# A change to a kernel

A Trainium2 kernel in raw Bass. Each change is traced through the code before it is run; then its result is given, and at the end why.

## The inputs

From the reference program:

~~~python
D_MODEL = 1024
BATCH = 1
SEQ = 128
DEPTH = 2
DEC_BATCH = 1
DEC_SEQ = 256
PAST_LEN = 128
GRID_W = 64
N_MIXERS = 2
N_RWKV_LAYERS = (DEPTH + 1) // 2
N_NA_LAYERS = DEPTH // 2
HEAD_DIM = 64
N_HEADS = D_MODEL // HEAD_DIM
DECAY_LORA = 64
ICLR_LORA = 64
GATE_LORA = 128
WIN_ROWS = 8
WIN_COLS = 16
N_GROUPS = 4
EXPERTS_PER_GROUP = 4
N_EXPERTS = N_GROUPS * EXPERTS_PER_GROUP
TOP_K_IN_GROUP = 2
D_EXPERT = 256
N_MOD = 6
NORM_EPS = 1e-6
GN_EPS = 64e-5
ATTN_BLOCK = 128
kernel_name = 'bidir_rwkv7_natten_hmoe_step'
~~~

The reference program's inputs, by name, type and shape:

~~~text
x_prompt: float32 [1, 128, 1024]
x_sample: float32 [1, 256, 1024]
c: float32 [1, 1024]
state_rwkv: float32 [1, 1, 2, 16, 64, 64]
cache_na_k: float32 [1, 1, 128, 16, 64]
cache_na_v: float32 [1, 1, 128, 16, 64]
c_ctx: float32 [1024]
norm_mix: float32 [2, 1024]
norm_ffn: float32 [2, 1024]
ada_w: float32 [2, 1024, 6144]
ada_b: float32 [2, 6144]
rwkv_mu: float32 [1, 6, 1024]
rwkv_w_r: float32 [1, 1024, 1024]
rwkv_w_k: float32 [1, 1024, 1024]
rwkv_w_v: float32 [1, 1024, 1024]
rwkv_w_o: float32 [1, 1024, 1024]
rwkv_w0: float32 [1, 2, 1024]
rwkv_w1: float32 [1, 2, 1024, 64]
rwkv_w2: float32 [1, 2, 64, 1024]
rwkv_a0: float32 [1, 2, 1024]
rwkv_a1: float32 [1, 2, 1024, 64]
rwkv_a2: float32 [1, 2, 64, 1024]
rwkv_g1: float32 [1, 1024, 128]
rwkv_g2: float32 [1, 128, 1024]
rwkv_k_k: float32 [1, 1024]
rwkv_k_a: float32 [1, 1024]
rwkv_r_k: float32 [1, 16, 64]
rwkv_lnx_g: float32 [1, 1024]
rwkv_lnx_b: float32 [1, 1024]
na_w_qkv: float32 [1, 1024, 3072]
na_w_o: float32 [1, 1024, 1024]
na_rpb: float32 [1, 16, 15, 31]
moe_w_grp: float32 [2, 1024, 4]
moe_b_grp: float32 [2, 4]
moe_w_exp: float32 [2, 1024, 16]
moe_b_exp: float32 [2, 16]
moe_w1: float32 [2, 16, 1024, 256]
moe_w3: float32 [2, 16, 1024, 256]
moe_w2: float32 [2, 16, 256, 1024]
final_norm: float32 [1024]
~~~

## The kernel

This version passes the check below. Parts that the changes do not touch are left out, as marked.

~~~python
from contextlib import ExitStack
import numpy as np
import concourse.bass as bass
from concourse import mybir
F32 = mybir.dt.float32
BF16 = mybir.dt.bfloat16
I32 = mybir.dt.int32
ALU = mybir.AluOpType
ACT = mybir.ActivationFunctionType
AX = mybir.AxisListType
P = 128
D = 1024
DC = D // P
CTX, LAT = 128, 256
T = CTX + LAT
NT = T // P
H, HD = 16, 64
NS = 6
PIECE = 2048
NE, DE = 16, 256
BT = 64
OVER = 2 * T // (BT + 1)
BLOCKS = NE + OVER
PAIRS = (BLOCKS + 1) // 2
THRESHOLDS = T // BT - 1
NOWHERE = 1 << 20
PAIR = [(0, 1), (2, 3)] + [(4 + j, NE + j) for j in range(OVER)] + [(NE - 1,)]
# ... lines 28 to 35 left out
V_NMIX, V_NFFN, V_FIN, V_C, V_CCTX, V_MU, V_KK, V_KA, V_RK = 0, 16, 32, 40, 48, 56, 104, 112, 120
# ... lines 37 to 39 left out
S_Y, S_PF, S_PB, S_AF, S_AB, S_R, S_K, S_V, S_NKK = range(9)
# ... lines 41 to 58 left out
    earlier = s[:, None] < s[None, :]
# ... lines 60 to 90 left out
class Kernel:
    def __init__(self, nc, a, ctx):
# ... lines 93 to 100 left out
        self.ws = sb("ws", [P, 2 * 4864])
        self.ident = sb("ident", [P, P])
# ... lines 103 to 122 left out
        self.psum = ctx.enter_context(nc.psum_tensor("psum", [P, 8, 512], F32))
        self.side = [self.slab[:, i, D:D + PIECE] for i in (S_PB, S_AF, S_K, S_V, S_NKK, S_PF)]
        self.side_in = nc.alloc_semaphore(name="side_in")
        self.ring_in = [nc.alloc_semaphore(name=f"ring_in{i}") for i in range(NS)]
# ... lines 127 to 130 left out
    def sem(self, name):
        self.phase_sems.append(self.nc.alloc_semaphore(name=name))
        return self.phase_sems[-1]
    def block(self):
        def run(body):
            with self.nc.Block() as block:
                body(block)
            self.nc.clear_and_free_semaphores(self.phase_sems)
            self.nc.all_engine_barrier()
            self.phase_sems = []
        return run
    def act3(self, s):
        return self.slab[:, s, 0:DC * T].rearrange("p (c t) -> p c t", c=DC)
    def tok3(self, s):
        return self.slab[:, s, 0:NT * D].rearrange("p (n d) -> p n d", n=NT)
# ... lines 146 to 189 left out
def load_piece(k, eng, n, first=0):
    if n >= len(k.plan) or k.plan[n] is None:
        return
    slot, before = n % NS, n - NS
    while before >= first and k.plan[before] is None and before not in k.used:
        before -= NS
    if before >= first and before in k.used:
        sem, value = k.used[before]
        eng.wait_ge(sem, value)
    for dst, src in k.plan[n](slot):
        eng.dma_start(dst, src).then_inc(k.ring_in[slot], 16)
def load_side(k, eng, layer, pieces):
    for i in pieces:
        name, e = (("moe_w1", "moe_w3", "moe_w2")[i // 2], PAIR[SIDE][i % 2])
        eng.dma_start(k.side[i], k.a[name][layer][e].rearrange("(p c) n -> p (c n)", p=P)).then_inc(k.side_in, 16)
def take_piece(k, eng, n):
    eng.wait_ge(k.ring_in[n % NS], k.arrival[n])
    return k.ring[:, n % NS, :]
def prefetch(k, eng, first, last):
    for n in range(first + NS, last + NS):
        load_piece(k, eng, n, first)
# ... lines 211 to 215 left out
def phase_inputs(k):
# ... lines 217 to 229 left out
    def _(block):
        @block.sync
        def _(sp):
            sp.dma_start(k.ident[:], a["c_ident"]).then_inc(consts_in, 16)
            for n, at, m in rvecs[0:5]:
                sp.dma_start(rows[0][at:at + m, :], flat(a[n])).then_inc(vec_in, 16)
            for n in range(pieces):
                load_piece(k, sp, n)
# ... lines 238 to 258 left out
        def _(pool):
            nc.gpsimd.memset(k.silu_c[:, :, 2:32], 0.0).then_inc(sig_c, 1)
            nc.gpsimd.memset(k.eps[:], EPS).then_inc(sig_c, 1)
            pool.wait_ge(masks_in, 96)
            nc.gpsimd.tensor_copy(k.causal[:].rearrange("p d k t -> p (d k t)"), masks[:, 0:4 * P]).then_inc(sig_c, 1)
            nc.gpsimd.tensor_copy(k.level[:].rearrange("p d l t -> p (d l t)"), masks[:, 4 * P:]).then_inc(sig_c, 1)
# ... lines 265 to 282 left out
        def _(dve):
            dve.wait_ge(vec_t, 1)
            nc.vector.tensor_copy(k.vec[:], vp).then_inc(vec_ok, 1)
            dve.wait_ge(vec_ok, 1)
            nc.vector.tensor_scalar(k.omka[:], k.vec[:, V_KA:V_KA + 8], -1.0, 1.0, ALU.mult, ALU.add).then_inc(x_half, 1)
            dve.wait_ge(x_t, 8)
            nc.vector.tensor_copy(x3[:, 0:4, :], k.psum[:, 0:4, 0:T]).then_inc(x_half, 1)
# ... lines 290 to 295 left out
class Norm:
    ACT_PART, POOL_PART, DVE_PART = (0, 2, 4, 6), (1, 3, 5), (7,)
    SQ = 5000
    def __init__(self, k, name, x_slab, h_slab, tmp_slab, v_gain, mod_at, banks):
        self.k, self.mod_at = k, mod_at
        names = ("squared", "added", "summed", "rooted", "inverted", "spread", "scaled", "gained", "moved")
        (self.squared, self.added, self.summed, self.rooted, self.inverted, self.spread, self.scaled, self.gained, self.moved) = (
            k.sem(f"{name}_{n}") for n in names)
# ... lines 304 to 307 left out
        self.total, self.sq = k.ws[:, at:at + T], [k.ws[:, at + T * (i + 1):at + T * (i + 2)] for i in range(2)]
# ... lines 309 to 312 left out
    def square(self, act, c):
# ... lines 314 to 316 left out
        self.k.nc.scalar.activation(dst, self.x[:, c, :], ACT.Square).then_inc(self.squared, 1)
    def add(self, dve, c):
        dve.wait_ge(self.squared, c + 1)
        if c > 1:
            dve.wait_ge(self.added, c - 1)
        self.k.nc.vector.tensor_tensor(self.total, self.total, self.sq[c % 2], ALU.add).then_inc(self.added, 1)
    def mean_of_total(self, pe, sums=DC - 1):
# ... lines 324 to 327 left out
        last.then_inc(self.summed, 1)
    def mean_of(self, c, squares):
        for n in range(NT):
            last = self.k.nc.tensor.matmul(self.ms[:, n:n + 1], squares[:, P * n:P * n + P], self.k.mean[:, 0:1],
                                           start=c == 0 and n == 0, stop=c == DC - 1 and n == NT - 1)
        last.then_inc(self.summed, 1)
    def warm_root(self):
        self.k.nc.scalar.activation(self.warm, self.k.eps[:], ACT.Sqrt).then_inc(self.moved, 1)
    def take_root(self, act, sums):
        act.wait_ge(self.summed, sums)
        self.k.nc.scalar.activation(self.root, self.ms, ACT.Sqrt, bias=self.k.eps[:]).then_inc(self.rooted, 1)
    def invert(self, dve):
        dve.wait_ge(self.rooted, 1)
        self.k.nc.vector.reciprocal(self.inverse, self.root).then_inc(self.inverted, 1)
    def broadcast(self, pe):
        pe.wait_ge(self.inverted, 1)
        for n in range(NT):
            last = self.k.nc.tensor.matmul(self.rstd[:, P * n:P * n + P], self.inverse[:, n:n + 1].to_broadcast([P, P]), self.k.ident[:],
                                           start=True, stop=True)
        last.then_inc(self.spread, 1)
    def scale(self, dve):
        dve.wait_ge(self.spread, 1)
        for c in range(DC):
            self.k.nc.vector.tensor_tensor(self.tmp[:, c, :], self.x[:, c, :], self.rstd, ALU.mult).then_inc(self.scaled, 1)
    def gains(self):
        at = self.mod_at + DC
        self.k.nc.vector.scalar_tensor_tensor(self.gs, self.k.mod[:, at:at + DC, :], 1.0,
                                              self.gain.unsqueeze(2).to_broadcast([P, DC, 2]), ALU.add, ALU.mult).then_inc(self.gained, 1)
    def shift_act(self, act, part):
        act.wait_ge(self.gained, 1)
        for c in part:
            act.wait_ge(self.scaled, c + 1)
            for s, (t0, t1) in enumerate(((0, CTX), (CTX, T))):
                self.k.nc.scalar.activation(self.h[:, c, t0:t1], self.tmp[:, c, t0:t1], ACT.Identity,
                                            bias=self.k.mod[:, self.mod_at + c, s:s + 1], scale=self.gs[:, c, s:s + 1]).then_inc(self.moved, 1)
    def shift_on(self, eng, ops, part):
        eng.wait_ge(self.gained, 1)
        for c in part:
            eng.wait_ge(self.scaled, c + 1)
            for s, (t0, t1) in enumerate(((0, CTX), (CTX, T))):
                ops.tensor_scalar(self.h[:, c, t0:t1], self.tmp[:, c, t0:t1], self.gs[:, c, s:s + 1],
                                  self.k.mod[:, self.mod_at + c, s:s + 1], ALU.mult, ALU.add).then_inc(self.moved, 1)
    def scale_final(self, dve):
        dve.wait_ge(self.spread, 1)
# ... lines 372 to 374 left out
def phase_ada(k):
    nc = k.nc
    first = k.taken
# ... lines 378 to 381 left out
    norm = Norm(k, "mix0", S_Y, S_PF, S_NKK, V_NMIX, 0, (2, 3))
    squares = k.act3(S_AF)
    @k.block()
    def _(block):
# ... lines 386 to 403 left out
        def _(sp):
            prefetch(k, sp, first, first + DC - 2)
        @block.scalar
        def _(act):
            norm.warm_root()
            for g in range(4):
                nc.scalar.activation(squares[:, 2 * g:2 * g + 2, :], norm.x[:, 2 * g:2 * g + 2, :], ACT.Square).then_inc(norm.squared, 1)
            norm.take_root(act, 1)
            act.wait_ge(multiplied, DC)
            nc.scalar.copy(rows, k.psum[:, 0, :]).then_inc(copied, 1)
            norm.shift_act(act, (0, 1, 2))
        @block.gpsimd
        def _(pool):
            norm.shift_on(pool, nc.gpsimd, (3, 4))
        @block.vector
        def _(dve):
            for i, m in enumerate((4, 2)):
                dve.wait_ge(norm.squared, 4) if i == 0 else dve.wait_ge(norm.added, 1)
                nc.vector.tensor_tensor(squares[:, 0:m, :], squares[:, 0:m, :], squares[:, m:2 * m, :], ALU.add).then_inc(norm.added, 1)
            dve.wait_ge(norm.added, 2)
            nc.vector.tensor_tensor(norm.total, squares[:, 0, :], squares[:, 1, :], ALU.add).then_inc(norm.added, 1)
# ... lines 425 to 428 left out
            nc.vector.tensor_tensor(k.mod[:, 0:16, :].rearrange("p (g t) s -> p g t s", g=4), acc,
                                    bias.unsqueeze(3).to_broadcast([P, 4, 4, 2]), ALU.add).then_inc(added, 1)
# ... lines 431 to 433 left out
def phase_rwkv_project(k):
    nc = k.nc
    first = k.taken
# ... lines 437 to 444 left out
    zeros, zero_ok, zero_out = k.slab[:, S_NKK, 0:512], k.sem("zero_ok"), k.sem("zero_out")
# ... lines 446 to 449 left out
    def _(block):
        @block.vector
        def _(dve):
# ... lines 453 to 458 left out
            for g in range(2):
                nc.vector.scalar_tensor_tensor(dx[:, 4 * g:4 * g + 4, :], dx[:, 4 * g:4 * g + 4, :], 0.5,
                                               h[:, 4 * g:4 * g + 4, :], ALU.mult, ALU.subtract).then_inc(step, 1)
# ... lines 462 to 508 left out
        def _(sp):
            for n in range(first + NS - 2, first + NS):
                load_piece(k, sp, n, n)
            prefetch(k, sp, first, first + 14)
        @block.gpsimd
        def _(pool):
            nc.gpsimd.memset(zeros, 0.0).then_inc(zero_ok, 1)
# ... lines 516 to 521 stand in the diff
                                  zeros.rearrange("p (u t) -> p u t", u=4)).then_inc(zero_out, 16)
            act.wait_ge(proj, 1)
            nc.scalar.activation(t1, bank(0)[:, 0:T], ACT.Tanh).then_inc(read_out, 1)
            act.wait_ge(proj, 2)
# ... lines 526 to 532 left out
                    nc.scalar.copy(dst[:, c, :], bank(o)[:, 0:T]).then_inc(read_out, 1)
                    o += 1
            for j in range(4):
                for n in range(NT):
# ... lines 537 to 543 stand in the diff
    k.taken += 1
    names = ("z_done", "z_read", "consts2_in", "scanned", "kk_scaled", "kk_squared", "kk_summed", "kk_copied", "kk_rooted",
             "kk_floored", "kk_inverse", "cast_done", "nkk_ok", "state_in", "state_turned", "state_ok", "edges_ok", "mid_ok",
# ... lines 547 to 552 left out
    norm2, norm, inverse = (k.ws[0:H, 2200 + T * i:2200 + T * i + T] for i in range(3))
    mid = [k.ws[:, 3356 + 24 * d:3356 + 24 * d + 24] for d in range(2)]
    state = k.ws[0:HD, 3410:3410 + 2 * D]
    k3, kk, sq = k.act3(S_K), k.act3(S_NKK), k.act3(S_AF)
    rates = k.p4(S_Y)
# ... lines 558 to 560 left out
    def _(block):
        @block.tensor
        def _(pe):
# ... lines 564 to 577 left out
            for c in range(DC):
                pe.wait_ge(kk_squared, c + 1)
                last = nc.tensor.matmul(k.psum[0:H, 6, 0:T], k.headsum[:, c, :], sq[:, c, :], start=c == 0, stop=c == DC - 1)
# ... lines 581 to 596 left out
        def _(sp):
            sp.dma_start(reset, k.a["c_reset"]).then_inc(consts2, 16)
            sp.dma_start(k.ws[0:H, 1160:1160 + D], k.a["c_headcast"]).then_inc(consts2, 16)
            sp.dma_start(state.rearrange("i (e h j) -> i e h j", e=2, h=H),
                         k.a["state_rwkv"][0, 0].rearrange("e h i j -> i e h j")).then_inc(state_in, 16)
            for i in range(4):
                load_ada(k, sp, i)
            prefetch(k, sp, first, first + 1)
        @block.scalar
        def _(act):
# ... lines 607 to 614 left out
            for c in range(DC):
                act.wait_ge(kk_scaled, c + 1)
                nc.scalar.activation(sq[:, c, :], kk[:, c, :], ACT.Square).then_inc(kk_squared, 1)
# ... lines 618 to 632 left out
        def _(dve):
# ... lines 634 to 643 left out
            for d in range(2):
# ... lines 645 to 648 left out
                nc.vector.tensor_tensor(p, p, mid[d].unsqueeze(2).to_broadcast([P, DC * NT, P + 1]), ALU.subtract).then_inc(centred, 1)
# ... lines 650 to 657 left out
            for d, (e, n) in enumerate(((k.ep0, 1), (k.epe, 2))):
                nc.vector.tensor_tensor(k.s0t[:, d, :, :], k.psum[:, d, :].rearrange("p (c i) -> p c i", c=DC),
                                        e[:, d, :, n:n + 1].to_broadcast([P, DC, HD]), ALU.mult).then_inc(state_ok, 1)
# ... lines 661 to 663 left out
ADA = [(0, j) for j in range(4, 12)] + [(1, j) for j in range(12)]
ADA_SLOTS = (5, 0, 1, 2)
def load_ada(k, eng, i):
    n, half = divmod(i, 2)
    layer, j = ADA[n]
    src = k.a["ada_w"][layer].rearrange("(c p) n -> p c n", p=P)[:, 4 * half:4 * half + 4, 512 * j:512 * j + 512]
    eng.dma_start(k.ring[:, ADA_SLOTS[i % 4], :].rearrange("p (c n) -> p c n", c=4), src).then_inc(k.ada_in[i % 4], 16)
def phase_scan(k):
# ... lines 672 to 690 left out
    ROUNDS = [(step, q) for step in range(3) for q in range(4)]
    LAST = ROUNDS[-1]
# ... lines 693 to 745 left out
    def _(block):
# ... lines 747 to 932 left out
        def _(act):
# ... lines 934 to 959 left out
            def mod_copy(r):
                for n, o in blocks(r):
                    layer, j = ADA[n]
# ... lines 963 to 1004 left out
        def _(dve):
# ... lines 1006 to 1048 left out
            for step, q in ROUNDS:
# ... lines 1050 to 1058 left out
                for i, l in enumerate(LEVELS):
                    for d, b in enumerate(D2):
# ... lines 1061 to 1063 left out
                        nc.vector.tensor_tensor(b.t1.rearrange("p u (b m) -> p u b m", m=1 << l), src,
                                                mask.unsqueeze(1).to_broadcast([P, 4, 64 >> l, 1 << l]), ALU.mult).then_inc(t_ok[d], 1)
# ... lines 1066 to 1110 left out
        def _(pool):
# ... lines 1112 to 1116 left out
            def solve(r):
                pool.wait_ge(small_in, 32 * r + 32)
                pool.wait_ge(rest_ok[0], 2 * r + 2)
                for j in range(1, 15):
# ... lines 1121 to 1124 left out
                    nc.gpsimd.tensor_tensor(scratch[:, 0:n, 0:j], small[:, j + 1:16, j:j + 1].to_broadcast([64, n, j]),
                                            small[:, j:j + 1, 0:j].to_broadcast([64, n, j]), ALU.mult).then_inc(solved, 1)
# ... lines 1127 to 1146 left out
            for step, q in ROUNDS:
                odd = q % 2
                r = 4 * step + q
                for d, b in enumerate(D2):
                    n = TILE[step][d]
                    pool.wait_ge(y_ok[d], 2 * r + 2)
                    nc.gpsimd.tensor_copy(b.v.rearrange("p c e n -> p (c e n)"),
                                          k.tok3(S_V)[:, n, bass.ds(256 * q, 256)]).then_inc(staged[d], 1)
# ... lines 1155 to 1229 left out
def phase_rwkv_out(k):
    nc = k.nc
    first = k.taken
# ... lines 1233 to 1243 left out
    y, sq, tb = k.act3(S_Y), k.act3(S_PF), k.act3(S_PB)
    norm, router_in = Norm(k, "ffn0", S_AB, S_Y, S_PF, V_NFFN, 24, (3, 4)), k.sem("ffn0_router_in")
    af, ab, r3, k3, v3, xt, x = (k.act3(S_AF), k.act3(S_AB), k.act3(S_R), k.act3(S_K), k.tok3(S_V), k.tok3(S_NKK), k.act3(S_AB))
    @k.block()
    def _(block):
# ... lines 1249 to 1323 left out
        def _(pool):
            for g in range(4):
                nc.gpsimd.tensor_tensor(tb[:, 2 * g:2 * g + 2, :], af[:, 2 * g:2 * g + 2, :], ab[:, 2 * g:2 * g + 2, :], ALU.add).then_inc(rates_sum, 1)
            norm.shift_on(pool, nc.gpsimd, Norm.POOL_PART)
        @block.scalar
        def _(act):
            for c in range(DC):
                act.wait_ge(less_mean, c + 1)
                nc.scalar.activation(sq[:, c, :], y[:, c, :], ACT.Square).then_inc(y_squared, 1)
# ... lines 1333 to 1351 left out
        def _(dve):
# ... lines 1353 to 1394 left out
            norm.shift_on(dve, nc.vector, Norm.DVE_PART)
def load_router(k, layer, eng, sem):
# ... lines 1397 to 1399 left out
    for n, lo, hi in (("grp", 0, 4), ("exp", 4, 20)):
        eng.dma_start(w[:, :, lo:hi], a["moe_w_" + n][layer].rearrange("(c p) n -> p c n", p=P)).then_inc(sem, 16)
        eng.dma_start(bias[:, lo:hi], a["moe_b_" + n][layer].partition_broadcast(P)).then_inc(sem, 16)
    eng.dma_start(k.ws[:, 180:192], a["c_order"]).then_inc(sem, 16)
    eng.dma_start(k.ws[:, 1024:1024 + P + 2 * NT + THRESHOLDS + 2 * PAIRS], a["c_count"]).then_inc(sem, 16)
def phase_router(k, layer, h_slab):
# ... lines 1406 to 1408 left out
    (padded, part_done, part_ok, logit_done, logit_ok, step, group, exps, rows_turned, rows_read, rows_out,
     chosen, ranked, rank_ok, placed, listed, top_ok) = (k.sem(f"router{layer}_{n}") for n in names)
    h, rows = k.act3(h_slab), k.tok3(S_R)
# ... lines 1412 to 1418 left out
    listed_as = k.ws[:, 1024 + P + 2 * NT + THRESHOLDS:1024 + P + 2 * NT + THRESHOLDS + 2 * PAIRS]
    at = [192]
    def buf(*shape):
        n = int(np.prod(shape))
        v = k.ws[:, at[0]:at[0] + n]
        at[0] += n
        names = "abcd"[:len(shape)]
        return v if len(shape) == 1 else v.rearrange(f"p ({' '.join(names)}) -> p {' '.join(names)}",
                                                     **dict(zip(names, shape)))
    G5 = NG + 1
    lg, gexp, gsum = buf(NT, 20), buf(NT, 4), buf(NT)
    m1, m2, top = (buf(NT * G5) for _ in range(3))
    d1, d2, d3, mark, one1, one2, both4 = (buf(NT * G5, EPG) for _ in range(7))
    m2_g, m2_of, e2, den = buf(NT, NG), buf(NT), buf(NT), buf(NT)
    at[0] = 1200
# ... lines 1434 to 1444 stand in the diff
    five = lg.rearrange("p n (g j) -> p (n g) j", g=G5)
    rel, one_g = (v.rearrange("p (n g) j -> p n g j", n=NT)[:, :, 0, :] for v in (d1, one1))
    in_group = [v.rearrange("p (n g) j -> p n g j", n=NT)[:, :, 1:G5, :] for v in (one1, one2)]
    def wide(v, n=4):
        return v.unsqueeze(2).to_broadcast([P, v.shape[1], n])
    @k.block()
    def _(block):
        @block.sync
        def _(sp):
            load_side(k, sp, layer, range(5, 6))
            for n in range(NT):
                sp.wait_ge(rows_read, 2 * n + 2)
                sp.dma_start(a["h_rows"][P * n:P * n + P, :], rows[:, n, :]).then_inc(rows_out, 16)
            sp.wait_ge(rows_out, 16 * NT)
        @block.tensor
        def _(pe):
            def turn_rows(i):
# ... lines 1462 to 1464 left out
                for c in range(4):
                    last = nc.tensor.transpose(k.psum[:, 3 + i % 4, P * c:P * c + P], h[:, 4 * g + c, P * n:P * n + P], k.ident[:])
# ... lines 1467 to 1481 left out
            for n in range(NT):
                for m in range(n + 1):
                    nc.tensor.matmul(k.psum[:, 7, NE * n:NE * n + NE], k.causal[:, 0, 0, :] if m == n else ones,
# ... lines 1485 to 1495 left out
        def _(act):
            for i in range(2 * NT):
                act.wait_ge(rows_turned, i + 1)
                nc.scalar.copy(rows[:, i // 2, :].rearrange("t (c p) -> t p c", c=DC)[:, 64 * (i % 2):64 * (i % 2) + 64, :],
                               k.psum[:, 3 + i % 4, :].rearrange("t (p c) -> t p c", c=DC)).then_inc(rows_read, 1)
            act.wait_ge(group, 1)
            nc.scalar.activation(gexp, rel, ACT.Exp).then_inc(exps, 1)
            act.wait_ge(top_ok, 1)
            nc.scalar.activation(e2, m2_of, ACT.Exp).then_inc(exps, 1)
        @block.gpsimd
        def _(pool):
            nc.gpsimd.memset(w[:, :, 20:32], 0.0).then_inc(padded, 1)
            nc.gpsimd.memset(ones, 1.0).then_inc(chosen, 1)
            nc.gpsimd.memset(minus, -1.0).then_inc(padded, 1)
            nc.gpsimd.memset(over[:, 0:1], 0.0).then_inc(padded, 1)
        @block.vector
        def _(dve):
# ... lines 1513 to 1524 left out
            nc.vector.tensor_tensor(lg, k.psum[:, 1, 0:NT * 20].rearrange("p (n j) -> p n j", n=NT),
                                    bias.unsqueeze(1).to_broadcast([P, NT, 20]), ALU.add).then_inc(logit_ok, 1)
            dve.wait_ge(logit_ok, 1)
            then(nc.vector.tensor_reduce(m1, five, AX.X, ALU.max))
            nc.vector.tensor_tensor(d1, five, wide(m1), ALU.subtract).then_inc(group, 1)
# ... lines 1530 to 1542 left out
            total, rank = k.psum[:, 7, 3 * NE:4 * NE], k.psum[:, 7, 0:NT * NE].rearrange("p (n e) -> p n e", n=NT)
            dve.wait_ge(padded, 3)
            then(nc.vector.tensor_tensor(beyond, total.unsqueeze(2).to_broadcast([P, NE, THRESHOLDS]),
                                         bound.unsqueeze(1).to_broadcast([P, NE, THRESHOLDS]), ALU.is_gt))
            then(nc.vector.tensor_reduce(over[:, 1:1 + NE], beyond, AX.X, ALU.add))
            then(nc.vector.tensor_tensor_scan(off, over[:, 0:NE], minus, float(NE), ALU.add, ALU.add))
            then(nc.vector.tensor_copy(whole, rank))
            then(nc.vector.tensor_scalar(whole, whole, BT.bit_length() - 1, None, ALU.logical_shift_right))
            then(nc.vector.scalar_tensor_tensor(pos, whole, -float(BT), rank, ALU.mult, ALU.add))
            then(nc.vector.scalar_tensor_tensor(blk, whole, 1.0, off.unsqueeze(1).to_broadcast([P, NT, NE]), ALU.mult, ALU.add))
            then(nc.vector.scalar_tensor_tensor(blk, rank, float(BT), blk, ALU.is_ge, ALU.mult))
            then(nc.vector.tensor_tensor(blk, blk, count[:, 0:NE].unsqueeze(1).to_broadcast([P, NT, NE]), ALU.add))
            for i, src in enumerate((pos, blk)):
                then(nc.vector.tensor_tensor(prod[:, i], pick.rearrange("p k n e -> p k (n e)"),
                                             src.rearrange("p n e -> p (n e)").unsqueeze(1).to_broadcast([P, 2, NT * NE]), ALU.mult))
            nc.vector.tensor_reduce(where.rearrange("p s m -> p (s m)"), prod.rearrange("p s k (n e) -> p (s k n) e", e=NE),
                                    AX.X, ALU.add).then_inc(rank_ok, 1)
            dve.wait_ge(rank_ok, 1)
            then(nc.vector.tensor_tensor(in_blk, listed_as.unsqueeze(1).to_broadcast([P, 2 * NT, 2 * PAIRS]),
                                         where[:, 1].unsqueeze(2).to_broadcast([P, 2 * NT, 2 * PAIRS]), ALU.is_equal))
            nc.vector.tensor_tensor(in_blk, in_blk, row_id.unsqueeze(2).to_broadcast([P, 2 * NT, 2 * PAIRS]), ALU.mult).then_inc(placed, 1)
            nc.vector.tensor_tensor(in_pos, count[:, 0:BT].unsqueeze(1).to_broadcast([P, 2 * NT, BT]),
                                    where[:, 0].unsqueeze(2).to_broadcast([P, 2 * NT, BT]), ALU.is_equal).then_inc(placed, 1)
            then(nc.vector.tensor_tensor(m2_g, m2.rearrange("p (n g) -> p n g", n=NT)[:, :, 1:G5], one_g, ALU.mult))
            nc.vector.tensor_reduce(m2_of, m2_g, AX.X, ALU.add).then_inc(top_ok, 1)
            then(nc.vector.scalar_tensor_tensor(over_at, off, 1.0 - NE, count[:, 0:NE], ALU.add, ALU.add))
            then(nc.vector.tensor_tensor(flags, count[:, 0:OVER].unsqueeze(2).to_broadcast([P, OVER, NE]),
                                         over_at.unsqueeze(1).to_broadcast([P, OVER, NE]), ALU.is_ge))
            then(nc.vector.tensor_reduce(found, flags, AX.X, ALU.add))
            then(nc.vector.tensor_reduce(total_over, over[:, 1:1 + NE], AX.X, ALU.add))
            dve.wait_ge(listed, 1)
            rows_at = k.psum[:, 2, 0:PAIRS]
            then(nc.vector.tensor_scalar(missing, rows_at, 0.5, float(NOWHERE), ALU.is_lt, ALU.mult))
            then(nc.vector.tensor_scalar(second, rows_at, T + 0.5, -float(T), ALU.is_ge, ALU.mult))
# ... lines 1577 to 1579 left out
            then(nc.vector.tensor_scalar(unused, count[:, 0:OVER], total_over, float(NOWHERE), ALU.is_ge, ALU.mult))
            then(nc.vector.scalar_tensor_tensor(found, found, float(P), unused, ALU.mult, ALU.add))
            then(nc.vector.tensor_scalar(k.overflow_rows, found, row_id[:, 0:1], NE * P * layer - P - 1.0, ALU.add, ALU.add))
            dve.wait_ge(exps, 2)
            then(nc.vector.tensor_reduce(gsum, gexp, AX.X, ALU.add))
            then(nc.vector.scalar_tensor_tensor(den, e2, 1.0, gsum, ALU.add, ALU.mult))
# ... lines 1586 to 1593 stand in the diff
    k.taken += len(ringed)
    names = ("gathered0", "gathered1", "y_out0", "y_out1", "turned", "turn_read", "h_done", "silu_ok", "hid_ok", "flipped", "flip_ok",
             "y_done", "y_half0", "y_half1")
# ... lines 1597 to 1602 stand in the diff
    ys = [k.slab[:, i, 2 * D:3 * D] for i in (S_Y, S_R)]
    silu, hid, turned_hid = ([k.ws[:, at + 256 * i:at + 256 * i + 256] for i in range(2)] for at in (2048, 3072, 4096))
    def groups(s):
        return range(len(PAIR[s]))
    def parts(s):
        return BT * len(PAIR[s])
    def h_bank(s, kind):
        return 7 if kind else 2 + s % 2
    def side_at(s, kind, g):
        return 2 * kind + g if s == SIDE else 3 * (s % 2) + kind
    side_used = {}
    def taken(pe, s, kind, g):
        if (s, kind, g) in ringed:
            return take_piece(k, pe, first + ringed.index((s, kind, g)))
        i = side_at(s, kind, g)
        if s == SIDE:
            pe.wait_ge(k.side_in, 16 * NS * (layer + 1))
# ... lines 1620 to 1622 left out
    def spent(s, kind, g, event):
        if (s, kind, g) in ringed:
            k.used[first + ringed.index((s, kind, g))] = event
        else:
            side_used[s, side_at(s, kind, g)] = event
    @k.block()
    def _(block):
        @block.tensor
        def _(pe):
            def turn(s):
# ... lines 1633 to 1636 left out
                for c in range(DC):
                    last = nc.tensor.transpose(k.psum[:, c // 4, P * (c % 4):P * (c % 4) + n],
                                               rows[s % 2][0:n, P * c:P * c + P], k.ident[0:n, 0:n])
                last.then_inc(turned, 1)
            def inner(s):
                pe.wait_ge(turn_read, 2 * s + 2)
                for kind in range(2):
                    if kind and s:
                        pe.wait_ge(hid_ok, s)
                    w = [piece_cols(taken(pe, s, kind, g)) for g in groups(s)]
                    for c in range(DC):
                        for g in groups(s):
                            last = nc.tensor.matmul(k.psum[BT * g:BT * g + BT, h_bank(s, kind), 0:DE],
                                                    cols_[s % 2][:, c, BT * g:BT * g + BT], w[g][:, c, :],
                                                    start=c == 0, stop=c == DC - 1)
                    last.then_inc(h_done, 1)
                    for g in groups(s):
                        spent(s, kind, g, (h_done, 2 * s + kind + 1))
            def flip(s):
                n = parts(s)
                pe.wait_ge(hid_ok, s + 1)
                if s:
                    pe.wait_ge(flip_ok, s)
                for f in range(2):
                    at = 256 * (s % 2) + P * f
                    last = nc.tensor.transpose(k.psum[:, 4, at:at + n], hid[s % 2][0:n, P * f:P * f + P], k.ident[0:n, 0:n])
                last.then_inc(flipped, 1)
            def outer(s):
                w = [taken(pe, s, 2, g).rearrange("p (f n) -> p f n", f=2) for g in groups(s)]
                pe.wait_ge(flip_ok, s + 1)
                if s:
                    pe.wait_ge(y_half0, s)
                    pe.wait_ge(y_half1, s)
                for half in range(2):
                    for f in range(2):
                        for g in groups(s):
                            last = nc.tensor.matmul(k.psum[BT * g:BT * g + BT, 5 + half, :],
                                                    turned_hid[s % 2][:, P * f + BT * g:P * f + BT * g + BT],
                                                    w[g][:, f, 512 * half:512 * half + 512], start=f == 0, stop=f == 1)
# ... lines 1676 to 1681 stand in the diff
                if s + 1 < PAIRS:
# ... lines 1683 to 1691 stand in the diff
                n = parts(s)
                if s >= 2:
                    pool.wait_ge(turned, s - 1)
# ... lines 1695 to 1697 left out
            def put(s):
                n = parts(s)
                pool.wait_ge(y_half0, s + 1)
                pool.wait_ge(y_half1, s + 1)
                nc.gpsimd.indirect_dma_start(a["y_rows"], bass.IndirectOffsetOnAxis(ap=k.block_rows[0:n, s:s + 1], axis=0),
                                             ys[s % 2][0:n, :], None, bounds_check=2 * T - 1, oob_is_err=False).then_inc(y_out[s % 2], 16)
            def overflow(s):
                for kind in range(3):
                    i = side_at(s, kind, 1)
                    pool.wait_ge(*side_used[max(s - 2, SIDE), i])
                    table = a[("moe_w1", "moe_w3", "moe_w2")[kind]].rearrange("l e (p c) n -> (l e p) (c n)", p=P)
                    j = PAIR[s][1] - NE
                    nc.gpsimd.indirect_dma_start(k.side[i], None, table,
                                                 bass.IndirectOffsetOnAxis(ap=k.overflow_rows[:, j:j + 1], axis=0),
                                                 bounds_check=2 * NE * P - 1, oob_is_err=False).then_inc(over_in[i], 16)
            gather(0)
            gather(1)
            for s in range(PAIRS):
                if s:
                    put(s - 1)
                if s + 2 < PAIRS:
# ... lines 1719 to 1727 stand in the diff
                n = parts(s)
                act.wait_ge(turned, s + 1)
                if s >= 2:
# ... lines 1731 to 1735 left out
            for s in range(PAIRS):
                n = parts(s)
                act.wait_ge(h_done, 2 * s + 1)
                if s >= 2:
                    act.wait_ge(hid_ok, s - 1)
                nc.scalar.activation(silu[s % 2][0:n], k.psum[0:n, h_bank(s, 0), 0:DE], ACT.Silu).then_inc(silu_ok, 1)
                if s + 1 < PAIRS:
                    turn_out(s + 1)
                act.wait_ge(y_done, 2 * s + 1)
# ... lines 1745 to 1752 stand in the diff
                dve.wait_ge(h_done, 2 * s + 2)
                if s >= 2:
                    dve.wait_ge(flipped, s - 1)
                nc.vector.tensor_tensor(hid[s % 2][0:n].rearrange("s (f q) -> s q f", f=2), silu[s % 2][0:n].rearrange("s (q f) -> s q f", f=2),
                                        k.psum[0:n, h_bank(s, 1), 0:DE].rearrange("s (q f) -> s q f", f=2), ALU.mult).then_inc(hid_ok, 1)
# ... lines 1758 to 1760 left out
                nc.vector.tensor_copy(turned_hid[s % 2].rearrange("q (f s) -> q f s", f=2)[:, :, 0:n],
                                      k.psum[:, 4, 256 * (s % 2):256 * (s % 2) + 256].rearrange("q (f s) -> q f s", f=2)[:, :, 0:n]).then_inc(flip_ok, 1)
                dve.wait_ge(y_done, 2 * s + 2)
# ... lines 1764 to 1830 stand in the diff
    first = k.taken
    k.taken += 12
    proj, read_out, kt_done, kt_ok, stored = (k.sem("qkv_" + n) for n in ("done", "read", "kt_done", "kt_ok", "stored"))
# ... lines 1834 to 1837 left out
    h, q3, k3, v3 = k.act3(S_Y), k.act3(S_PF), k.act3(S_PB), k.tok3(S_V)
# ... lines 1839 to 1842 left out
    slabs = k.slab[:, S_R:S_K + 1, :].rearrange("p s n -> p (s n)")
# ... lines 1844 to 1849 left out
    def _(block):
# ... lines 1851 to 1877 left out
        def _(sp):
            sp.dma_start(k_tok, a["cache_na_k"][0, 0].rearrange("t h d -> t (h d)")).then_inc(ctx_in, 16)
            sp.dma_start(v_tok, a["cache_na_v"][0, 0].rearrange("t h d -> t (h d)")).then_inc(ctx_in, 16)
            prefetch(k, sp, first, first + 12)
            sp.wait_ge(kt_ok, 1)
            sp.dma_start(a["new_k"][0, 0].rearrange("t h d -> t (h d)"), new_k).then_inc(stored, 16)
            sp.wait_ge(read_out, 28)
            sp.dma_start(a["new_v"][0, 0].rearrange("t h d -> t (h d)"), v3[:, 0, :]).then_inc(stored, 16)
            sp.wait_ge(stored, 32)
# ... lines 1887 to 1911 left out
        def _(dve):
            nc.vector.memset(k.ws[0:H, 1024:1024 + 15 * P], 0.0).then_inc(padded, 1)
            dve.wait_ge(kt_done, 1)
            nc.vector.tensor_copy(new_k.rearrange("p (b n) -> p b n", b=2), k.psum[:, 6:8, :]).then_inc(kt_ok, 1)
            dve.wait_ge(bias_in, 192)
            dve.wait_ge(cap_in, 16)
            for g in range(4):
                part = bias[:, 4 * g:4 * g + 4].rearrange("p h e n -> p (h e) n")
                nc.vector.tensor_tensor(part, part, cap.unsqueeze(1).to_broadcast([P, 24, GRID]), ALU.min).then_inc(capped, 1)
            dve.wait_ge(kc_done, 1)
            nc.vector.tensor_copy(kc.rearrange("p c t -> p (c t)").rearrange("p (b n) -> p b n", b=2), k.psum[:, 6:8, :]).then_inc(kc_ok, 1)
def phase_attention(k):
# ... lines 1924 to 1954 left out
    def _(block):
# ... lines 1956 to 2059 left out
        def _(dve):
# ... lines 2061 to 2087 left out
            def put(c):
                dve.wait_ge(o_done, c + 1)
                o = k.psum[:, 6 + c % 2, :]
                nc.vector.tensor_copy(ot[:, c, CTX:T].rearrange("p (r n) -> p r n", n=GRID),
                                      o[:, 0:LAT].rearrange("p (r n) -> p r n", n=GRID)[:, :, ::-1]).then_inc(o_ok, 1)
                nc.vector.tensor_copy(ot[:, c, 0:CTX], o[:, LAT:LK]).then_inc(o_ok, 1)
# ... lines 2094 to 2105 left out
def phase_na_out(k):
    nc = k.nc
    first = k.taken
# ... lines 2109 to 2111 left out
    norm, router_in = Norm(k, "ffn1", S_AB, S_Y, S_PF, V_NFFN + 8, 72, (0, 1)), k.sem("ffn1_router_in")
# ... lines 2113 to 2129 left out
        def _(sp):
            load_router(k, 1, sp, router_in)
            load_side(k, sp, 1, range(5))
            for n in (first + 10, first + 11):
                load_piece(k, sp, n, n)
            for n in range(first + 6, first + 10):
                load_piece(k, sp, n, first)
            sp.wait_ge(router_in, 112)
        @block.scalar
        def _(act):
            norm.warm_root()
            for m in range(DC):
                act.wait_ge(added, 2 * m + 2)
                norm.square(act, m)
            norm.take_root(act, 1)
            norm.shift_act(act, Norm.ACT_PART)
        @block.gpsimd
        def _(pool):
            norm.shift_on(pool, nc.gpsimd, Norm.POOL_PART)
# ... lines 2149 to 2160 left out
def phase_store(k, y_slab, out_slab):
    nc = k.nc
    turned, read_out, stored = (k.sem("store_" + n) for n in ("turned", "read", "stored"))
    y, out = k.act3(y_slab), k.tok3(out_slab)
    @k.block()
    def _(block):
        @block.tensor
        def _(pe):
            for n in range(NT):
                for g in range(2):
                    for c in range(4):
                        last = nc.tensor.transpose(k.psum[:, 2 * n + g, P * c:P * c + P], y[:, 4 * g + c, P * n:P * n + P], k.ident[:])
                    last.then_inc(turned, 1)
        @block.vector
        def _(dve):
            for n in range(NT):
                for g in range(2):
                    dve.wait_ge(turned, 2 * n + g + 1)
                    nc.vector.tensor_copy(out[:, n, 512 * g:512 * g + 512], k.psum[:, 2 * n + g, :]).then_inc(read_out, 1)
        @block.sync
        def _(sp):
            for n in range(NT):
                sp.wait_ge(read_out, 2 * n + 2)
                dst = k.a["y_prompt"][0] if n == 0 else k.a["y_sample"][0, P * (n - 1):P * n, :]
                sp.dma_start(dst, out[:, n, :]).then_inc(stored, 16)
            sp.wait_ge(stored, 48)
# ... lines 2187 to 2193 left out
def program(nc, a, ctx):
    k = Kernel(nc, a, ctx)
    add_pieces(k)
    steps = [
        lambda: phase_inputs(k),
        lambda: phase_ada(k),
        lambda: phase_rwkv_project(k),
        lambda: phase_rwkv_rates(k),
# ... lines 2202 to 2215 stand in the diff
        s()
    return k
def kernel(**inputs):
# ... lines 2219 to 2223 left out
    for n, x in {**given, **constants()}.items():
        arrays[n] = x
        a[n] = nc.dram_tensor(n, x.shape, F32, kind="ExternalInput").ap()
    for n, shape in OUTPUTS:
        a[n] = nc.dram_tensor(n, shape, F32, kind="ExternalOutput").ap()
    a["h_rows"] = nc.dram_tensor("h_rows", (T, D), F32, kind="Internal").ap()
    a["y_rows"] = nc.dram_tensor("y_rows", (2 * T, D), F32, kind="Internal").ap()
    a["scratch"] = nc.dram_tensor("scratch", (H, 15, P), F32, kind="Internal").ap()
    a["bands"] = nc.dram_tensor("bands", (2, 4 * 8320), F32, kind="Internal").ap()
    a["inverses"] = nc.dram_tensor("inverses", (2, 2, 4 * 16512), F32, kind="Internal").ap()
    with ExitStack() as ctx:
        program(nc, a, ctx)
    got = run_bass_kernel_spmd(nc, [arrays], core_ids=[0]).results[0]
    return tuple(got[n] for n, _ in OUTPUTS)
~~~

## The check

Each version is built for the chip and then run in the instruction-level simulator with its race detector on. The run must end, and the outputs must be finite and agree with the reference within bounds. A version can fail by a data race, a semaphore race, a deadlock, NaN or inf, wrong values, a read of memory that it has not written, or a refusal by the build. The simulator fills memory that was never written with NaN and refuses most reads of bytes that still belong to an earlier tile.

## Change 1, to the kernel above

~~~diff
--- before.py
+++ after.py
@@ -516,6 +516,8 @@
         @block.scalar
         def _(act):
             act.wait_ge(zero_ok, 1)
+            act.dma_start(k.a["y_rows"].rearrange("(p a) (b n) -> p (a b) n", p=P, n=512),
+                          zeros.unsqueeze(1).to_broadcast([P, 4 * T // P, 512])).then_inc(zero_out, 16)
             for d in range(2):
                 for i in range(2):
                     act.dma_start(k.a["inverses"][d, i].rearrange("(u n) -> u n", u=4)[:, 0:P * P].rearrange("u (s t) -> s u t", t=P),
@@ -537,7 +539,7 @@
                     act.wait_ge(proj, o + 1)
                     nc.scalar.copy(v3[:, n, 256 * j:256 * j + 256], bank(o)[:, 0:256]).then_inc(read_out, 1)
                     o += 1
-            act.wait_ge(zero_out, 64)
+            act.wait_ge(zero_out, 80)
 def phase_rwkv_rates(k):
     nc = k.nc
     first = k.taken
@@ -1434,11 +1436,11 @@
     pick = buf(2, NT, NE)
     left, blk, pos = (buf(NT, NE) for _ in range(3))
     whole = left.bitcast(I32)
-    prod, where = buf(2, 2, NT * NE), buf(2, 2 * NT)
+    prod, where = buf(2, 2, NT * NE), k.ws[:, WHERE_AT:WHERE_AT + 4 * NT].rearrange("p (s m) -> p s m", s=2)
     over, over_at, off, flags = buf(1 + NE), buf(NE), buf(NE), buf(OVER, NE)
     found, unused, total_over = buf(OVER), buf(OVER), buf(1)
     missing, row_f, second = buf(PAIRS), buf(PAIRS), buf(PAIRS)
-    in_pos, in_blk = buf(2 * NT, BT), buf(2 * NT, 2 * PAIRS)
+    in_pos, in_blk = k.ws[:, POS_AT:POS_AT + 2 * NT * BT].rearrange("p (m r) -> p m r", m=2 * NT), buf(2 * NT, 2 * PAIRS)
     beyond, minus = buf(NE, THRESHOLDS), buf(NE)
     both, ones = k.ones16[:, P:P + NT * NE], k.ones16[:, 0:P]
     weight = k.ws[:, WEIGHT_AT:WEIGHT_AT + 2 * NT].rearrange("p (k n) -> p k n", k=2)
@@ -1586,8 +1588,9 @@
             then(nc.vector.reciprocal(weight[:, 0], den))
             then(nc.vector.tensor_tensor(weight[:, 1], weight[:, 0], e2, ALU.mult))
 ROUTER_W = 6400
+WHERE_AT, POS_AT, LAST_AT = 7200, 7220, 7620
 WEIGHT_AT = 1192
-def phase_moe(k, layer):
+def phase_moe(k, layer, x_slab, name, v_gain, mod_at):
     nc, a = k.nc, k.a
     first = k.taken
     ringed = [(s, kind, g) for s, pair in enumerate(PAIR) if s != SIDE for kind in range(3) for g, b in enumerate(pair) if b < NE]
@@ -1597,6 +1600,20 @@
     gathered0, gathered1, y_out0, y_out1, turned, turn_read, h_done, silu_ok, hid_ok, flipped, flip_ok, y_done, y_half0, y_half1 = (
         k.sem(f"moe{layer}_{n}") for n in names)
     over_in = [k.sem(f"moe{layer}_over_in{i}") for i in range(NS)]
+    fetched = [k.sem(f"moe{layer}_fetched{n}") for n in range(NT)]
+    names = ("late_ok", "weight_ok", "spread", "spread_ok", "spread_turned", "last_ok", "weighed", "summed", "y_turned", "x_added")
+    late_ok, weight_ok, spread, spread_ok, spread_turned, last_ok, weighed, summed, y_turned, x_added = (
+        k.sem(f"moe{layer}_{n}") for n in names)
+    got = [k.tok3(S_K), k.tok3(S_V)]
+    x = k.act3(x_slab)
+    norm = Norm(k, name, x_slab, S_Y, S_PF, v_gain, mod_at, (0, 1))
+    weight = k.ws[:, WEIGHT_AT:WEIGHT_AT + 2 * NT]
+    in_pos = k.ws[:, POS_AT:POS_AT + 2 * NT * BT].rearrange("p (m r) -> p m r", m=2 * NT)
+    block_of = k.ws[:, WHERE_AT + 2 * NT:WHERE_AT + 4 * NT]
+    at_last = k.ws[:, LAST_AT:LAST_AT + 2 * NT]
+    by_token = k.ws[:, LAST_AT + 16:LAST_AT + 16 + NT * BT].rearrange("p (n r) -> p n r", n=NT)
+    by_row = k.ws[0:BT, LAST_AT + 240:LAST_AT + 240 + T]
+    LAST = PAIRS - 1
     gathered, y_out = (gathered0, gathered1), (y_out0, y_out1)
     rows = [k.slab[:, S_R, D * i:D * i + D] for i in range(2)]
     cols_ = [k.slab[:, S_Y, D * i:D * i + D].rearrange("p (c s) -> p c s", c=DC) for i in range(2)]
@@ -1676,6 +1693,12 @@
                     last.then_inc(y_done, 1)
                 for g in groups(s):
                     spent(s, 2, g, (y_done, 2 * s + 2))
+            def last_rows():
+                pe.wait_ge(spread_ok, NT)
+                for n in range(NT):
+                    last = nc.tensor.transpose(k.psum[0:BT, 7, P * n:P * n + P], by_token[:, n, :], k.ident[:])
+                last.then_inc(spread_turned, 1)
+            last_rows()
             turn(0)
             for s in range(PAIRS):
                 inner(s)
@@ -1683,9 +1706,32 @@
                     turn(s + 1)
                 flip(s)
                 outer(s)
+            for c in range(DC):
+                if c in (0, 4):
+                    pe.wait_ge((y_half0, y_half1)[c // 4], PAIRS)
+                nc.tensor.matmul(k.psum[:, c, 0:T], ys[LAST % 2][0:BT, P * c:P * c + P], by_row, start=True, stop=False)
+            for n in range(NT):
+                pe.wait_ge(summed, n + 1)
+                for c in range(DC):
+                    last = nc.tensor.matmul(k.psum[:, c, P * n:P * n + P], got[1][:, n, P * c:P * c + P], k.ident[:],
+                                            start=False, stop=n == NT - 1)
+                    if n == NT - 1:
+                        last.then_inc(y_turned, 1)
+            pe.wait_ge(x_added, 4)
+            for c in range(DC):
+                pe.wait_ge(norm.squared, c + 1)
+                norm.mean_of(c, norm.total if c == 0 else norm.sq[c % 2])
+            norm.broadcast(pe)
         @block.sync
         def _(sp):
-            prefetch(k, sp, first, first + len(ringed))
+            prefetch(k, sp, first, first + len(ringed) - 3)
+            for parity, puts in ((0, (LAST + 1) // 2), (1, LAST // 2)):
+                sp.wait_ge(y_out[parity], 16 * puts)
+            for n in range(NT):
+                for i in range(2):
+                    sp.dma_start(got[i][:, n, :], a["y_rows"][T * i + P * n:T * i + P * n + P, :]).then_inc(fetched[n], 16)
+            for n in range(first + len(ringed) - 3, first + len(ringed)):
+                load_piece(k, sp, n + NS, first)
         @block.gpsimd
         def _(pool):
             def gather(s):
@@ -1719,9 +1765,8 @@
                     gather(s + 2)
                 if 2 <= s + 1 < PAIRS - 1:
                     overflow(s + 1)
-            put(PAIRS - 1)
-            pool.wait_ge(y_out0, 16 * ((PAIRS + 1) // 2))
-            pool.wait_ge(y_out1, 16 * (PAIRS // 2))
+            pool.wait_ge(y_out0, 16 * ((LAST + 1) // 2))
+            pool.wait_ge(y_out1, 16 * (LAST // 2))
         @block.scalar
         def _(act):
             def turn_out(s):
@@ -1745,8 +1790,30 @@
                 if s >= 2:
                     act.wait_ge(y_out[s % 2], 16 * (s // 2))
                 nc.scalar.copy(ys[s % 2][0:n, 0:512], k.psum[0:n, 5, :]).then_inc(y_half0, 1)
+            norm.warm_root()
+            for c in range(DC):
+                act.wait_ge(x_added, 2 * c + 2)
+                if c >= 3:
+                    act.wait_ge(norm.summed, c - 1)
+                nc.scalar.activation(norm.total if c == 0 else norm.sq[c % 2], x[:, c, :], ACT.Square).then_inc(norm.squared, 1)
+            norm.take_root(act, DC)
+            if mod_at is not None:
+                norm.shift_act(act, (0, 2, 4, 5))
         @block.vector
         def _(dve):
+            nc.vector.tensor_scalar(at_last, block_of, float(PAIR[LAST][0]), None, ALU.is_equal).then_inc(late_ok, 1)
+            dve.wait_ge(late_ok, 1)
+            nc.vector.tensor_tensor(at_last, at_last, weight, ALU.mult).then_inc(late_ok, 1)
+            dve.wait_ge(late_ok, 2)
+            nc.vector.tensor_tensor(weight, weight, at_last, ALU.subtract).then_inc(weight_ok, 1)
+            for n in range(NT):
+                nc.vector.tensor_scalar(by_token[:, n, :], in_pos[:, n, :], at_last[:, n:n + 1], None, ALU.mult).then_inc(spread, 1)
+            for n in range(NT):
+                dve.wait_ge(spread, n + 1)
+                nc.vector.scalar_tensor_tensor(by_token[:, n, :], in_pos[:, NT + n, :], at_last[:, NT + n:NT + n + 1], by_token[:, n, :],
+                                               ALU.mult, ALU.add).then_inc(spread_ok, 1)
+            dve.wait_ge(spread_turned, 1)
+            nc.vector.tensor_copy(by_row, k.psum[0:BT, 7, 0:T]).then_inc(last_ok, 1)
             for s in range(PAIRS):
                 n = parts(s)
                 dve.wait_ge(silu_ok, s + 1)
@@ -1764,67 +1831,23 @@
                 if s >= 2:
                     dve.wait_ge(y_out[s % 2], 16 * (s // 2))
                 nc.vector.tensor_copy(ys[s % 2][0:n, 512:D], k.psum[0:n, 6, :]).then_inc(y_half1, 1)
-def phase_moe_out(k, layer, x_slab, name, v_gain, mod_at):
-    nc, a = k.nc, k.a
-    fetched = [k.sem(f"moe{layer}_fetched{n}") for n in range(NT)]
-    weighed, summed, y_turned, x_added = (k.sem(f"moe{layer}_{n}") for n in ("weighed", "summed", "y_turned", "x_added"))
-    got = [k.tok3(S_R), k.tok3(S_PF)]
-    x = k.act3(x_slab)
-    norm = Norm(k, name, x_slab, S_Y, S_PF, v_gain, mod_at, (0, 1))
-    weight = k.ws[:, WEIGHT_AT:WEIGHT_AT + 2 * NT].rearrange("p (k n) -> p k n", k=2)
-    @k.block()
-    def _(block):
-        @block.sync
-        def _(sp):
-            for n in range(NT):
-                for i in range(2):
-                    sp.dma_start(got[i][:, n, :], a["y_rows"][T * i + P * n:T * i + P * n + P, :]).then_inc(fetched[n], 16)
-        @block.tensor
-        def _(pe):
-            for n in range(NT):
-                pe.wait_ge(summed, n + 1)
-                for c in range(DC):
-                    last = nc.tensor.transpose(k.psum[:, c, P * n:P * n + P], got[1][:, n, P * c:P * c + P], k.ident[:])
-                    if n == NT - 1:
-                        last.then_inc(y_turned, 1)
-            pe.wait_ge(x_added, 4)
-            for c in range(DC):
-                pe.wait_ge(norm.squared, c + 1)
-                norm.mean_of(c, norm.total if c == 0 else norm.sq[c % 2])
-            norm.broadcast(pe)
-        @block.scalar
-        def _(act):
-            norm.warm_root()
-            for c in range(DC):
-                act.wait_ge(x_added, 2 * c + 2)
-                if c >= 3:
-                    act.wait_ge(norm.summed, c - 1)
-                nc.scalar.activation(norm.total if c == 0 else norm.sq[c % 2], x[:, c, :], ACT.Square).then_inc(norm.squared, 1)
-            norm.take_root(act, DC)
-            if mod_at is not None:
-                norm.shift_act(act, Norm.ACT_PART)
-        @block.gpsimd
-        def _(pool):
-            if mod_at is not None:
-                norm.shift_on(pool, nc.gpsimd, Norm.POOL_PART)
-        @block.vector
-        def _(dve):
+            dve.wait_ge(weight_ok, 1)
             for n in range(NT):
                 dve.wait_ge(fetched[n], 32)
-                nc.vector.tensor_scalar(got[0][:, n, :], got[0][:, n, :], weight[:, 0, n:n + 1], None, ALU.mult).then_inc(weighed, 1)
+                nc.vector.tensor_scalar(got[0][:, n, :], got[0][:, n, :], weight[:, n:n + 1], None, ALU.mult).then_inc(weighed, 1)
                 dve.wait_ge(weighed, n + 1)
-                nc.vector.scalar_tensor_tensor(got[1][:, n, :], got[1][:, n, :], weight[:, 1, n:n + 1], got[0][:, n, :],
+                nc.vector.scalar_tensor_tensor(got[1][:, n, :], got[1][:, n, :], weight[:, NT + n:NT + n + 1], got[0][:, n, :],
                                                ALU.mult, ALU.add).then_inc(summed, 1)
+            if mod_at is not None:
+                norm.gains()
             for c in range(DC):
                 dve.wait_ge(y_turned, c + 1)
                 residual(k, dve, x, c, k.psum[:, c, 0:T], 48 * layer + 40, x_added)
+            norm.invert(dve)
             if mod_at is not None:
-                norm.gains()
-                norm.invert(dve)
                 norm.scale(dve)
-                norm.shift_on(dve, nc.vector, Norm.DVE_PART)
+                norm.shift_on(dve, nc.vector, (1, 3, 6, 7))
             else:
-                norm.invert(dve)
                 norm.scale_final(dve)
 def phase_qkv(k):
     nc, a = k.nc, k.a
@@ -2202,14 +2225,12 @@
         lambda: phase_scan(k),
         lambda: phase_rwkv_out(k),
         lambda: phase_router(k, 0, S_Y),
-        lambda: phase_moe(k, 0),
-        lambda: phase_moe_out(k, 0, S_AB, "mix1", V_NMIX + 8, 48),
+        lambda: phase_moe(k, 0, S_AB, "mix1", V_NMIX + 8, 48),
         lambda: phase_qkv(k),
         lambda: phase_attention(k),
         lambda: phase_na_out(k),
         lambda: phase_router(k, 1, S_Y),
-        lambda: phase_moe(k, 1),
-        lambda: phase_moe_out(k, 1, S_AB, "final", V_FIN, None),
+        lambda: phase_moe(k, 1, S_AB, "final", V_FIN, None),
         lambda: phase_store(k, S_Y, S_PF),
     ]
     for s in steps:
~~~

### Trace

1. The hunks in order.
 - phase_rwkv_project: one more zero DMA, into `y_rows`; the count goes 64 to 80.
 - phase_router: `where` goes to ws 7200, `in_pos` to ws 7220.
 - New constants, and a new signature for `phase_moe`.
 - Setup of phase_moe: ten new names, `got` on S_K and S_V, a Norm with banks (0, 1), `by_token`, `by_row`, `LAST`.
 - PE: `last_rows()` in bank 7, then closing accumulations in banks 0 to 7 and the norm.
 - SP: a shortened prefetch, waits, fetches, and the last three ring loads.
 - Pool: the last `put` is removed.
 - ACT and DVE: the norm tail, and a prologue on DVE.
 - phase_moe_out and its block boundary are removed.

2. Zero DMA. `y_rows` is 768 x 1024, which is 128 x 6144, or 12 pieces of 512 per partition. The source is [P, 12, 512], a broadcast of `zeros` behind `zero_ok`. The old count of 64 covers four DMAs, and 80 covers five. The block ends only after that wait, so the rows are finite before any fetch.

3. Space and layout. NT=3, BT=64, OVER=768//65=11, BLOCKS=27, PAIRS=14, LAST=13. `where` takes ws 7200..7211 and `in_pos` 7220..7603. `at_last` takes 7620..7625, `by_token` 7636..7827 and `by_row` 7860..8243. ws has 9728 columns. The ranges are disjoint, and they clear the printed silu, hid and turned_hid columns, which end at 4608. Some of Norm's addresses are left out. `block_of` is 7206..7211, which is where[:, 1] exactly.

4. Are the values right? PAIR[13] is (15,), and `blk` equals 15 only for expert 15 with rank below 64. `at_last` becomes the weight there and 0 elsewhere. `weight` minus `at_last` is then exactly 0 for those rows. Layer 0 multiplies zeroed rows by it, and layer 1 multiplies finite rows. `by_token[:, n]` adds choice 0 (index n) and choice 1 (index NT+n), which matches the k-major order of `in_pos`. Transposed, it is [64, 384]. The product with lhsT `ys[1][0:64, 128 of c]` gives feature by token. Unused row positions get coefficient 0, over finite stale rows. The values hold.

5. DVE prologue. `late_ok` 1 and 2 separate the first two writes from their reads. The second loop waits for `spread` n+1 before it rereads `by_token[:, n]`. PE waits for `spread_ok` 3 before its three transposes, each into psum[0:64, 7, 128n:128n+128]. The last one raises `spread_turned`, and DVE waits for 1 and copies bank 7 columns 0:384 into `by_row`, raising `last_ok`. The producer side is closed.

6. What stops PE from reusing bank 7 before that copy has ended? After `last_rows()` PE issues `turn(0)`, in banks 0 and 1, then `inner(0)`. The printed lines there are `pe.wait_ge(turn_read, 2 * s + 2)`, value 2 at s=0, and `if kind and s: pe.wait_ge(hid_ok, s)`, which is skipped at s=0. Kind 0 uses h_bank(0, 0)=2. Kind 1 uses h_bank(0, 1)=7 and writes psum[0:64, 7, 0:256] and psum[64:128, 7, 0:256]. The first touches the same bytes that DVE reads, partitions 0 to 63, columns 0:255.

7. Candidate chains from the DVE copy to that matmul. `last_ok` is created in the setup and raised in the copy, and no line waits on it. It is a new name, so unchanged omitted lines cannot wait on it. `turn_read` belongs to the turned tokens; the printed head of ACT's `turn_out` waits for `turned`, which PE raises. Its two increments are in lines left out, but the printed DVE loop opens with `silu_ok` and `h_done`, so DVE cannot supply them ahead of inner(0). `taken` waits for ring or side DMAs, ordered by gathers or earlier use, none by this DVE copy. The first DVE result that PE awaits after `last_rows()` is `hid_ok` 1 in `flip(0)`. DVE computes it after `h_done` 2, which follows the kind 1 matmuls. That chain runs the wrong way.

8. Could ordinary progress order them? The copy becomes ready when `spread_turned` reaches 1, while PE goes on with transposes and 16 kind 0 matmuls. That makes an early finish likely in time, yet it is no dependency. The Trainium skill's PSUM page says that TensorE writing and VectorE reading one bank and quadrant at once collide, with no arbitration, and asks for a semaphore guard by bank and quadrant. Here both use bank 7, quadrants 0 and 1, unguarded. At s=1 the wait for `hid_ok` 1 covers the bank, and s=13 waits for 13. Only the first trip is open.

9. Closing accumulations. For c=0..3 PE waits for `y_half0` 14, so ACT has read banks 2, 3 and 5. PE itself already waited for `hid_ok` 14 and `flip_ok` 14. For c=4 it waits for `y_half1` 14, which covers bank 6. The first matmul has start=True over all 384 columns; the three identity matmuls have start=False on those columns, so they add. `got` holds finite data behind `fetched`, weighting and `summed`. Sound.

10. `got` on S_K and S_V overlaps side pieces 2 and 3 at columns 1024..3071. SP first waits for y_out0 = 16*7 and y_out1 = 16*6. Put 12, the seventh even put, follows `y_half0` 13 and `y_half1` 13, hence the s=12 matmuls. Block 13 takes its weights from the ring. The overlap closes.

11. S_Y and the ring. Norm writes S_Y after x_added. cols_ has been used by then, and ys[0] was sent by put 12 before the fetches. ys[1] lies in S_R. `prefetch` ends three short, and the added loop loads those same three n+NS after the waits, each behind `k.used[n]`. The order has no cycle: the fetches need only put 12, not block 13's output. Pool waits for the same 112 and 96.

12. Norm tail. PE waits for `x_added` 4, so banks 0 and 1 are read before the mean and the broadcast. ACT takes chunks 0, 2, 4, 5 and DVE takes 1, 3, 6, 7, which together cover eight. The removed boundary costs nothing here.

13. Weighing: the values, the fetches and the closing banks hold. One fault stands, an unordered pair in bank 7 between DVE's `by_row` copy and PE's kind 1 matmuls of `inner(0)`. It arises in layer 0 and is missing from every schedule's ordering, so a race detector should report it first. The remaining doubt is whether the detector flags accesses that lie apart in simulated time.

Verdict before the run: it fails with a data race (chance of passing: 15 in 100).

### Result

The version failed with a data race.

~~~text
PsumBankConflict: PSUM bank conflict (core 0): PE WRITE(psum) and the earlier DVE READ(psum) both use PSUM bank 7, partitions 0-31, and nothing orders them: the earlier instruction is DVE instruction #768 and engine PE is only synchronized with DVE instructions through #767.
Prior Instruction I-9046 : DVE TensorCopy wait:S[moe0_spread_turned]>=1 out=[dt.float32@ws_set+7860:[[9728, 64], [1, 384]]] in=[dt.float32@psum_set+3584:[[4096, 64], [1, 384]]]  update:S[moe0_last_ok]++1
Current Instruction I-7581 :  PE Matmult wait:S[ring_in3]>=96 out=[dt.float32@psum_set+3584:[[4096, 64], [1, 256]]] in=[dt.float32@ring_set+4096:[[12288, 128], [1, 256]], dt.float32@slab_set:[[27864, 128], [1, 64]]] start_tensor_calc=True stop_tensor_calc=False tile_size=(128, 64) tile_position=(0, 0) 
~~~

## Trying a fix

Steps 6 and 7 found this. I-9046 is DVE's `by_row` copy, instruction #768, reading bank 7; I-7581 is PE's kind 1 matmul of `inner(0)`. PE knows DVE only through #767, since nothing waits for `last_ok`. The repair supplies that wait before bank 7 is rewritten.

~~~diff
--- before.py
+++ after.py
@@ -1661,4 +1661,6 @@
                     if kind and s:
                         pe.wait_ge(hid_ok, s)
+                    elif kind:
+                        pe.wait_ge(last_ok, 1)
                     w = [piece_cols(taken(pe, s, kind, g)) for g in groups(s)]
                     for c in range(DC):
~~~

At s=0 PE now waits for the end of the `by_row` copy before either kind 1 group writes bank 7, in both layers. The copy needs only `spread_turned`, which PE raises in `last_rows()` earlier, so no cycle forms, and the count of 1 is reached once. Later trips keep `hid_ok`. The remaining risk is a second fault in the merged tail, such as a Norm address in a left-out line; the trace found the printed parts sound. Chance of passing: 83 in 100.

The patched version passed the check.

The run confirms that the added wait removes the reported conflict and that no second fault shows in the check; the patched version was not run on a chip. The patch cures the fault: it gives up the overlap of the `by_row` copy with the kind 1 matmuls of `inner(0)`, which was the race. A wait for `last_ok` just before `turn(0)` would also serve, but would hold back the kind 0 matmuls too.

## Why change 1 failed

The deciding rule is in the Trainium skill's page on PSUM: two engines that touch one bank and quadrant must be ordered. Before the change no printed line of `phase_moe` had DVE read bank 7 ahead of `inner(0)`, so the guard could skip s=0.

The same page says that the hardware does not arbitrate: an overlap raises `PSUM_COLLISION` and can give wrong data. The chip is therefore exposed; the failing version was not run on one.

The trace in hindsight. The forecast before the run was right. Steps 6 and 7 decided it and hold: bank 7 is rewritten at s=0, and every printed chain from the copy was tested.

On the doubt in step 13, the detector reported the pair because nothing orders it; the message gives no times, so it does not show how far apart the two accesses lay. Step 7 leaned on left-out increments of `turn_read`, and the message bears it out. Step 3 left some Norm addresses open, step 4 rests on the unprinted contents of `c_count` and `pick`, and step 10 on the unprinted value of `SIDE`; the patched version shows no failure there. The trace named no second fault.

To carry over. When a prologue borrows a PSUM bank that a loop also writes, check that the loop's first write to that bank is ordered after the prologue's reader, by a direct wait or through a chain of waits, especially where the loop's own guard skips trip 0. A semaphore that is raised but never awaited orders nothing.
